# A change to a kernel

A Trainium2 kernel in raw Bass. Each change is traced through the code before it is run; then its result is given, and at the end why.

## The inputs

From the reference program:

~~~python
D_MODEL = 2048
BATCH = 1
SEQ = 256
DEPTH = 1
N_META = 16
BLOCK = 128
PAD = BLOCK - N_META
EPS = 1e-6
NEG = -1e30
FOX_HEADS = 8
FOX_HEAD_DIM = D_MODEL // 16
FOX_WIDTH = FOX_HEADS * FOX_HEAD_DIM
CONV_CH = D_MODEL // 2
CONV_K = 3
GLA_HEADS = 4
GLA_DK = D_MODEL // 16
GLA_DV = D_MODEL // 8
GLA_RANK = 16
GLA_TAU = 16.0
D_FF = D_MODEL * 11 // 4
MLP_CONV_K = 3
SPLIT_SIZES = (FOX_WIDTH, FOX_WIDTH, FOX_WIDTH, FOX_HEADS,
               CONV_CH, CONV_CH, CONV_CH,
               GLA_HEADS * GLA_DK, GLA_HEADS * GLA_DK, GLA_HEADS * GLA_DV, GLA_HEADS * GLA_DV, GLA_RANK,
               D_MODEL, D_MODEL, D_MODEL)
N_IN = sum(SPLIT_SIZES)
SPLIT_POINTS = tuple(sum(SPLIT_SIZES[:i + 1]) for i in range(len(SPLIT_SIZES) - 1))
FOX_F_START = 3 * FOX_WIDTH
kernel_name = 'hybrid_fox_shortconv_gla_block'
_drawn_inputs = setup_inputs
def setup_inputs(seed: int = 0) -> dict:
    key = jax.random.key(seed)
    ks = jax.random.split(key, 20)
    def nrm(k, shape, scale):
        return jax.random.normal(k, shape, jnp.float32) * scale
    w_in = nrm(ks[3], (DEPTH, D_MODEL, N_IN), D_MODEL ** -0.5)
    w_in = w_in.at[:, :, FOX_F_START:FOX_F_START + FOX_HEADS].multiply(0.1)
    return {
        'x': nrm(ks[0], (BATCH, SEQ, D_MODEL), 1.0),
        'meta_tokens': nrm(ks[1], (N_META, D_MODEL), 1.0),
        'norm1_g': 1.0 + nrm(ks[2], (DEPTH, D_MODEL), 0.1),
        'w_in': w_in,
        'fox_b_f': 3.0 + nrm(ks[4], (DEPTH, FOX_HEADS), 0.1),
        'gate_b': nrm(ks[5], (DEPTH, 3 * D_MODEL), 0.01),
        'conv_w': nrm(ks[6], (DEPTH, CONV_K, CONV_CH), CONV_K ** -0.5),
        'gla_w_g2': nrm(ks[7], (DEPTH, GLA_RANK, GLA_HEADS * GLA_DK), GLA_RANK ** -0.5),
        'gla_b_g': nrm(ks[8], (DEPTH, GLA_HEADS * GLA_DK), 0.1),
        'gla_norm_g': 1.0 + nrm(ks[9], (DEPTH, GLA_HEADS * GLA_DV), 0.1),
        'w_a_o': nrm(ks[10], (DEPTH, FOX_WIDTH, D_MODEL), FOX_WIDTH ** -0.5),
        'w_b_o': nrm(ks[11], (DEPTH, CONV_CH, D_MODEL), CONV_CH ** -0.5),
        'w_c_o': nrm(ks[12], (DEPTH, GLA_HEADS * GLA_DV, D_MODEL), (GLA_HEADS * GLA_DV) ** -0.5),
        'w_o': nrm(ks[13], (DEPTH, D_MODEL, D_MODEL), D_MODEL ** -0.5),
        'norm2_g': 1.0 + nrm(ks[14], (DEPTH, D_MODEL), 0.1),
        'w_up': nrm(ks[15], (DEPTH, D_MODEL, 2 * D_FF), D_MODEL ** -0.5),
        'mlp_conv_w': nrm(ks[16], (DEPTH, MLP_CONV_K, 2 * D_FF), MLP_CONV_K ** -0.5),
        'w_down': nrm(ks[17], (DEPTH, D_FF, D_MODEL), D_FF ** -0.5),
        'final_norm_g': 1.0 + nrm(ks[18], (D_MODEL,), 0.1),
    }
def setup_inputs(seed=0):
    import zlib
    import numpy as np
    out = dict(_drawn_inputs(seed))
    spreads = {}
    factors = {'fox_b_f': 50.656, 'gate_b': 24.155, 'gla_b_g': 4.522}
    for name, (base, spread) in spreads.items():
        noise = np.random.default_rng([zlib.crc32(name.encode()), seed]).standard_normal(out[name].shape)
        drawn = base * np.exp(spread * noise) if base else spread * noise
        out[name] = __import__('jax').numpy.asarray(drawn.astype(out[name].dtype))
    for name, factor in factors.items():
        out[name] = (out[name] * factor).astype(out[name].dtype)
    return out
~~~

## The kernel

This version passes the check below. Parts that the changes do not touch are left out, as marked.

~~~python
from contextlib import ExitStack
import concourse.bass as bass
from concourse import mybir
ALU = mybir.AluOpType
ACT = mybir.ActivationFunctionType
F32 = mybir.dt.float32
F32R = mybir.dt.float32r
AX_X = mybir.AxisListType.X
P = 128
EPS = 1e-6
NEG = -1e30
SLOTS = 4
LOOK = 3
KJ = 4
# ... lines 15 to 40 left out
def hybrid_layer(nc, x, meta_tokens, norm1_g, w_in, fox_b_f, gate_b, conv_w, gla_w_g2, gla_b_g,
                 gla_norm_g, w_a_o, w_b_o, w_c_o, w_o, norm2_g, w_up, mlp_conv_w, w_down,
                 final_norm_g, out):
    _, SEQ, D = x.shape
    META = meta_tokens.shape[0]
    T = META + SEQ
    KT = D // P
    FH = fox_b_f.shape[1]
    CONV_K, CH = conv_w.shape[1:]
    FW = w_a_o.shape[1]
    RANK, GK = gla_w_g2.shape[1:]
    GH = GK // P
# ... lines 53 to 59 left out
    C0 = Q0 - (CONV_K - 1)
    NC = T - C0
# ... lines 62 to 67 left out
    assert META == 2 * SB and SEQ == 2 * P and FW == CH == GV == 8 * P and DV == 2 * P and CONV_K == 3
# ... lines 69 to 81 left out
    NWC, XC = 32, 256
    BR = Phase(None, GH, [4] * 9, double=(3,))
    GT = Phase(BR, D // COLS, [4, 4, 4, 3, 3])
# ... lines 85 to 91 left out
    GT_SET = tuple(BR_SET[s] + BR.trips * BR_PER[s] for s in range(2))
# ... lines 93 to 95 left out
    with ExitStack() as ctx:
        def sem(name):
            return ctx.enter_context(nc.semaphore(name))
# ... lines 99 to 101 left out
        ps = ctx.enter_context(nc.psum_tensor("ps", [P, 8, 512], F32))
        AUX = [ps[:, 4 + b, :] for b in range(4)]
        def pset(s, n):
            return ps[:, 4:7:2, 0:n] if s == 2 else ps[:, 2 * s:2 * s + 2, 0:n]
        raw = sb("raw", [P, SLOTS, KJ * COLS])
        hi = sb("hi", [P, SLOTS, KJ * COLS], F32R)
        lo = sb("lo", [P, SLOTS, KJ * COLS], F32R)
        hT = sb("hT", [P, KT, T])
        par = sb("par", [P, 3 * KT + 3 * KT + 8 + GH])
        cvw = sb("cvw", [P, CONV_K, CH // P])
        mcw = sb("mcw", [P, CONV_K, 2 * FT])
        N2, NF, GB, GN, BG = KT, 2 * KT, 3 * KT, 6 * KT, 6 * KT + 8
        NPAR = BG + GH
        ones_r = sb("ones_r", [32 + FH, P], F32R)
        ident = sb("ident", [P, P])
# ... lines 117 to 123 left out
        g1 = sb("g1", [P, KT])
# ... lines 125 to 128 left out
        xh = sb("xh", [P, KT, T], F32R, xn_scope)
        xl = sb("xl", [P, KT, T], F32R, xn_scope)
        pro = ExitStack()
        xa = sb("xa", [P, XC], F32, pro)
        xb = sb("xb", [P, 2, D], F32, pro)
        prow = sb("prow", [P, 5, P], F32, pro)
        nw = sb("nw", [P, KT, NWC], F32, pro)
        nws = sb("nws", [P, KT, NWC], F32, pro)
        wg2 = sb("wg2", [P, GK], F32, pro)
        fsel = sb("fsel", [P, FH], F32, pro)
        msel = sb("msel", [P, META], F32, pro)
# ... lines 140 to 145 left out
        xsq = sb("xsq", [P, 2, 512], F32, pro)
        ssq = sb("ssq", [P, 9], F32, pro)
        sst = sb("sst", [P, 5, 3], F32, pro)
# ... lines 149 to 186 left out
        cc, ch = fv[:, :, 0:NC], fk[:, :, 0:NC]
# ... lines 188 to 205 left out
        mix_h = sb("mix_h", [P, KT, NQ], F32R, gtt)
        mix_l = sb("mix_l", [P, KT, NQ], F32R, gtt)
# ... lines 208 to 214 left out
        act_h = sb("act_h", [P, FT, SEQ], F32R, upt)
        act_l = sb("act_l", [P, FT, SEQ], F32R, upt)
        uu = sb("uu", [P, 2, NQ], F32, upt)
        yg = sb("yg", [P, 2, SEQ], F32, upt)
        yu = sb("yu", [P, 2, SEQ], F32, upt)
# ... lines 220 to 222 left out
        h3 = sb("h3", [P, 2, SEQ])
        hg = sb("hg", [P, 2, SEQ])
        sq3 = sb("sq3", [P, 2, SEQ])
# ... lines 226 to 228 left out
        panel_used = sem("panel_used")
        set_free = [sem("set0_free"), sem("set1_free")]
        vec = sem("vec")
        x_in = [sem(f"x_in{c}") for c in range(4)]
        xa_in, xa_ps, xa_copied, wg2_in = sem("xa_in"), sem("xa_ps"), sem("xa_copied"), sem("wg2_in")
        g1_in, g1_ps, g1_ok = sem("g1_in"), sem("g1_ps"), sem("g1_ok")
        narrow_in, narrow_ok = sem("narrow_in"), sem("narrow_ok")
        par_in = sem("par_in")
        small_in = sem("small_in")
        sp_turn = sem("sp_turn")
# ... lines 239 to 245 stand in the diff
        xg_hi, xg_lo = sem("xg_hi"), sem("xg_lo")
        narrow_ps, nrw_ready, f_abs = sem("narrow_ps"), sem("nrw_ready"), sem("f_abs")
        z_ps, z_abs, z_min, z_exp, z_log, f_log = (sem(n) for n in ("z_ps", "z_abs", "z_min", "z_exp", "z_log", "f_log"))
        gate_ready = sem("gate_ready")
# ... lines 250 to 269 left out
        def panel(buf, s):
            return buf[:, s, :].rearrange("p (j n) -> p j n", j=KJ)
# ... lines 272 to 279 left out
            return row[:, META:T].rearrange("p (c t) -> p c t", c=2)
        wi = w_in[0]
        block = ctx.enter_context(nc.Block())
        @block.sync
# ... lines 284 to 292 stand in the diff
                    sp.sem_inc(sp_turn, 1)
                s = ph.slot(q)
                sp.dma_start(panel(raw, s), w[k0 * P:(k0 + KJ) * P, bass.ds(col, COLS)].rearrange("(j p) n -> p j n", p=P)
                             ).then_inc(landed[s], 16)
            def branch_panels(i, p_, col):
                for q in range(4):
                    load(BR, i, 4 * p_ + q, wi, q * KJ, i * COLS + col)
            for i in range(BR.trips):
                for p_, col in enumerate((SC_C, SC_H, SC_B)):
                    branch_panels(i, p_, col)
                    if i + p_ == 0:
                        for at, src, rows in ((N2, norm2_g[0], KT), (NF, final_norm_g, KT),
                                              (GB, gate_b[0], 3 * KT), (GN, gla_norm_g[0], 8), (BG, gla_b_g[0], GH)):
                            sp.dma_start(prow[at:at + rows, 0, :], src.rearrange("(a b) -> a b", b=P)).then_inc(par_in, 16)
                        sp.dma_start(prow[0:CONV_K * CH // P, 1, :],
                                     conv_w[0].rearrange("k (a b) -> (k a) b", b=P)).then_inc(par_in, 16)
                        sp.dma_start(bf[:], fox_b_f[0].rearrange("(a b) -> a b", b=1)).then_inc(small_in, 16)
                        sp.wait_ge(g1_ps, 1)
                        for k in range(CONV_K):
                            sp.dma_start(prow[0:2 * FT, 2 + k, :], mlp_conv_w[0, k].rearrange("(a b) -> a b", b=P)).then_inc(par_in, 16)
                for q in range(4):
                    sp.wait_ge(lo_ready, BR.before(i, 12 + q))
                    s = BR.slot(12 + q)
                    for n, col in enumerate((GLA_Q, GLA_K)):
                        sp.dma_start(panel(raw, s)[:, :, n * P:(n + 1) * P],
                                     wi[q * KJ * P:(q + 1) * KJ * P, bass.ds(i * P + col, P)]
# ... lines 319 to 321 left out
            with sp.Fori(0, GT.trips) as i:
                for g in range(3):
                    for q in range(4):
                        load(GT, i, 4 * g + q, wi, q * KJ, i * COLS + (GATES + g * D))
                for g, w in enumerate((w_a_o, w_b_o, w_c_o)):
                    for q in range(2):
                        load(GT, i, 12 + 2 * g + q, w[0], q * KJ, i * COLS)
            with sp.Fori(0, WO.trips) as i:
                for q in range(8):
                    load(WO, i, q, w_o[0], (q % 4) * KJ, i * (2 * COLS) + (q // 4) * COLS)
            with sp.Fori(0, UP.trips) as i:
                for q in range(8):
                    load(UP, i, q, w_up[0], (q % 4) * KJ, i * COLS + (q // 4) * DFF)
            with sp.Fori(0, DN.trips) as i:
                for q in range(22):
                    load(DN, i, q, w_down[0], (q % 11) * KJ, i * (2 * COLS) + (q // 11) * COLS)
            for h in range(YP):
                for b in range(2):
                    sp.wait_ge(y_scaled, 2 * h + b + 1)
                    sp.dma_start(out[0, b * P:(b + 1) * P, h * (D // YP):(h + 1) * (D // YP)],
                                 ybuf[:, b, h * (D // YP):(h + 1) * (D // YP)]).then_inc(y_out, 16)
            sp.wait_ge(y_out, 2 * YP * 16)
        @block.gpsimd
        def _(pool):
            nc.gpsimd.memset(ident[:], 0.0).then_inc(const_set, 1)
            pool.wait_ge(const_set, 1)
            nc.gpsimd.affine_select(out=ident[:], in_=ident[:], compare_op=ALU.not_equal, fill=1.0, base=0,
# ... lines 349 to 364 left out
            for level, at in ((32, 0), (16, NA), (8, NA + 2 * P)):
                right = blocks(lmask[:, at:at + 2 * P], 2, 2 * level)[:, :, :, level:]
# ... lines 367 to 386 left out
            pool.wait_ge(g1_ok, 1)
            nc.gpsimd.tensor_tensor(nws[:], nw[:], g1[:].unsqueeze(2).broadcast_to([P, KT, NWC]), ALU.mult).then_inc(narrow_ok, 1)
        @block.scalar
        def _(act):
            def round_panel(ph, i, q):
                s = ph.slot(q)
                act.wait_ge(landed[s], ph.landed(i, q))
                act.wait_ge(panel_used, ph.before(i, q))
                nc.scalar.copy(hi[:, s, :], raw[:, s, :]).then_inc(hi_ready, 1)
# ... lines 396 to 441 stand in the diff
                        ins = nc.scalar.activation(flog[:, n * FS:(n + 1) * FS], AUX[n][0:FH, T:T + FS], ACT.Abs, bias=bf[:, 0:1])
                    ins.then_inc(f_abs, 1)
# ... lines 444 to 455 stand in the diff
            def mixers(i, q):
                if q == 0:
                    act.wait_ge(b_ready, i + 1)
                    nc.scalar.activation(bh[:], ball[:, bass.ds(i, 1), :].rearrange("p a t -> p (a t)"),
# ... lines 460 to 473 left out
                if q == 8:
                    act.wait_ge(kd_ps, i + 1)
                    nc.scalar.copy(kdtok0[:], AUX[0][0:META, 0:P])
                    nc.scalar.copy(kdtok[:], AUX[0][:, P:2 * P]).then_inc(kdtok_ready, 1)
                if q == 11:
                    act.wait_ge(gv_ps, i + 1)
                    nc.scalar.copy(gvt[:].rearrange("p c v -> p (c v)"), AUX[2][:, 0:2 * DV])
                    nc.scalar.copy(gvt0[:], AUX[3][0:META, 0:DV]).then_inc(gvt_ready, 1)
                if q == 13:
                    act.wait_ge(st0_ps, i + 1)
                    nc.scalar.copy(state[:, 0, :], AUX[3][:, 0:DV]).then_inc(st0_ready, 1)
                if q == 15:
                    act.wait_ge(go_ps, i + 1)
                    nc.scalar.activation(osq[:], ps[:, 5:8:2, Q0:T], ACT.Square)
# ... lines 488 to 491 left out
                if q == 17:
                    act.wait_ge(vt_ps, i + 1)
                    nc.scalar.copy(vtok[:].rearrange("p c h d -> p (c h d)"), AUX[2])
                    nc.scalar.copy(vtok0[:].rearrange("p h d -> p (h d)"), AUX[1][0:META, 0:2 * P]).then_inc(vtok_ready, 1)
# ... lines 496 to 498 left out
                if q == 21:
                    act.wait_ge(ctok_ps, i + 1)
                    nc.scalar.copy(ctok[:].rearrange("p b h -> p (b h)"), AUX[2][:, 0:2 * FH])
                    nc.scalar.copy(ctok0[:], AUX[2][0:QM, 2 * FH:3 * FH]).then_inc(ctok_copied, 1)
                if q in (22, 23):
                    h = q - 22
                    act.wait_ge(smax_ready, i * 2 + (h + 1))
                    for rows, a, b, t in ((P, 0, T, 0), (P, T, T + META + P, 1), (QM, T + META + P, 432, 2)):
                        ins = nc.scalar.activation(sc[0:rows, h, a:b], sc[0:rows, h, a:b], ACT.Exp,
                                                   bias=nmax[0:rows, h, t:t + 1], accum_out=psum_row[0:rows, h, t:t + 1])
# ... lines 509 to 512 left out
                if q in (26, 28):
# ... lines 514 to 517 left out
                    nc.scalar.copy(pt[:], AUX[0][:, 0:384])
                    nc.scalar.copy(pt0[:], AUX[2][0:META, 0:2 * P + QM]).then_inc(pt_copied, 1)
                if q == 27:
                    act.wait_ge(oc_full, i + 1)
                    nc.scalar.copy(bo_h[:, 2, bass.ds(i * 2, 2), :], sil[:]).then_inc(oc_hi, 1)
                if q == 30:
                    act.wait_ge(pv_ps, i * 2 + 2)
# ... lines 525 to 531 stand in the diff
                        mixers(i, q - SCQ)
                    elif i > 0:
                        mixers(i - 1, q + MXQ)
                    if q == SCQ - 1:
                        act.wait_ge(ob_full, i + 1)
                        nc.scalar.copy(bo_h[:, 1, bass.ds(i * 2, 2), :], cy).then_inc(ob_hi, 1)
            def gate_trip(i, first):
                for q in range(GT.n):
                    round_panel(GT, i, q + LOOK)
                    if first and q < SCQ:
                        mixers(BR.trips - 1, q + MXQ)
                    if first and q == 1:
                        nc.scalar.activation(warm[:], ones[:, 0:1], ACT.Sigmoid)
                    if q in (3, 7, 11):
                        g = q // 4
                        act.wait_ge(set_free[g % 2], i * 3 + (GT_SET[g % 2] + (1 + g // 2)))
                        for n in range(2):
                            ins = nc.scalar.activation(gate[:, g, n, :], gate[:, g, n, :], ACT.Sigmoid,
                                                       bias=par[:, bass.ds(i * 2 + (GB + g * KT + n), 1)])
                        ins.then_inc(gate_ready, 1)
                    if q == GT.n - 1:
                        act.wait_ge(mix_full, i + 1)
                        nc.scalar.copy(mix_h[:, bass.ds(i * 2, 2), :], mixf[:]).then_inc(mix_hi, 1)
# ... lines 555 to 557 left out
            with act.Fori(0, WO.trips) as i:
                for q in range(WO.n):
                    round_panel(WO, i, q + LOOK)
                    if q % 4 == 3:
                        pair = q // 4
                        act.wait_ge(set_free[pair], i + (WO_SET[pair] + 1))
                        nc.scalar.activation(osqm[:], hT[:, bass.ds(i * 4 + 2 * pair, 2), Q0:T], ACT.Square).then_inc(h2_squared, 1)
                        for n in range(2):
                            ins = nc.scalar.activation(xh[:, bass.ds(i * 4 + (2 * pair + n), 1), 0:NQ].rearrange("p a t -> p (a t)"),
                                                       hT[:, bass.ds(i * 4 + (2 * pair + n), 1), Q0:T].rearrange("p a t -> p (a t)"),
                                                       ACT.Copy, scale=par[:, bass.ds(i * 4 + (N2 + 2 * pair + n), 1)])
                        ins.then_inc(h2_hi, 1)
            def up_trip(i, first):
                for q in range(UP.n):
                    round_panel(UP, i, q + LOOK)
# ... lines 573 to 578 left out
                    if q == UP.n - 1:
                        act.wait_ge(act_full, i + 1)
                        nc.scalar.copy(act_h[:, bass.ds(i * 2, 2), :], yu[:]).then_inc(act_hi, 1)
# ... lines 582 to 584 left out
            def down_trip(i, last):
                for q in range(DN.n):
                    if not (last and q + LOOK >= DN.n):
                        round_panel(DN, i, q + LOOK)
                    if last and q == 2:
                        nc.scalar.activation(warm[:], ones[:, 0:1], ACT.Sqrt)
                    if q % 11 == 10:
                        pair = q // 11
                        act.wait_ge(set_free[pair], i + (DN_SET[pair] + 1))
                        nc.scalar.activation(sq3[:], h3[:], ACT.Square).then_inc(h3_squared, 1)
# ... lines 595 to 604 left out
        def _(dve):
            chain = [0, 0, 0]
            def link(ins):
                chain[2] += 1
                ins.then_inc(vec, 1)
# ... lines 610 to 620 left out
            def split_panel(ph, i, q):
                s = ph.slot(q)
                dve.wait_ge(hi_ready, ph.panel(i, q) + 1)
                nc.vector.tensor_tensor(lo[:, s, :], raw[:, s, :], hi[:, s, :].bitcast(F32),
                                        ALU.subtract).then_inc(lo_ready, 1)
# ... lines 626 to 636 left out
            def evacuate(dst, ph, i, q, st, n, a=0):
                pair_done(ph, i, q)
                r = rs1[:, a:a + n].unsqueeze(1).broadcast_to([P, 2, n])
                nc.vector.tensor_tensor(dst, pset(st, n), r, ALU.mult).then_inc(set_free[st], 1)
# ... lines 641 to 644 left out
            nc.vector.tensor_reduce(fsel[:], ident[:].rearrange("p (j r) -> p r j", r=NWC)[:, 0:FH, :], AX_X, ALU.add).then_inc(sel_ready, 1)
            nc.vector.tensor_reduce(msel[:], ident[:].rearrange("p (c m) -> p m c", m=META), AX_X, ALU.add).then_inc(sel_ready, 1)
            nc.vector.memset(sst[:], 1.0)
# ... lines 648 to 651 left out
            link(nc.vector.memset(subs(every[:])[:, :, 0:1], 1.0))
            dve.wait_ge(xa_ps, 1)
            for n in range(2):
                ins = nc.vector.tensor_copy(hT[:, n:KT:2, 0:META],
                                            ps[:, 1, n * P:(n + 1) * P].rearrange("p (c m) -> p c m", m=META))
# ... lines 657 to 680 stand in the diff
                    link(nc.vector.tensor_copy(sst[0:META, 3, 2:3], ps[0:META, 3, 0:1]))
                    linked(0)
# ... lines 683 to 689 stand in the diff
                    link(nc.vector.scalar_tensor_tensor(out=sst[:, 4, :], in0=sst[:, 4, :], scalar=-0.5, in1=sst[:, 0, :],
                                                        op0=ALU.mult, op1=ALU.mult))
                    linked(0)
                    link(nc.vector.scalar_tensor_tensor(out=sst[:, 2, :], in0=sst[:, 4, :], scalar=1.5, in1=sst[:, 2, :],
                                                        op0=ALU.add, op1=ALU.mult))
                    linked(0)
                    nc.vector.tensor_scalar(diag[:, 0:META], ident[:, 0:META], sst[:, 2, 2:3], None, ALU.mult)
# ... lines 697 to 710 stand in the diff
                        nc.vector.tensor_scalar(fmin[:, n * FS:(n + 1) * FS], AUX[n][0:FH, T:T + FS], bf[:, 0:1], 0.0, ALU.add, ALU.min)
                    for g in range(GH):
# ... lines 713 to 719 stand in the diff
                    dve.wait_ge(z_log, 1)
                    for g in range(GH):
                        for a, b in ((0, META), (META, META + P), (META + P, T)):
                            ins = nc.vector.tensor_tensor_scan(ball[:, g, a:b], zall[:, g, a:b], lall[:, g, a:b], 0.0, ALU.add, ALU.subtract)
# ... lines 724 to 728 left out
            def mixers(i, q):
# ... lines 730 to 732 left out
                if q == 14:
                    dve.wait_ge(st1_ready, i + 1)
                    link(nc.vector.memset(cst[:].bitcast(F32), 0.0))
                    for h in range(2):
                        ins = nc.vector.tensor_scalar(cneg[:, h, :], crow[:], ident[0:FH, bass.ds(i * 2 + h, 1)], -1.0,
# ... lines 738 to 759 left out
                if q == 5:
# ... lines 761 to 764 left out
                    for n, dst in ((1, kl), (0, ql)):
                        ins = nc.vector.tensor_tensor(dst[:, LV - 1, 0:META], last8, gqk[:, n, 0:META], ALU.mult)
                        if n:
                            link(ins)
                        ins = nc.vector.tensor_tensor(dst[:, :, META:T], ql[:, :, META:T],
# ... lines 770 to 867 left out
                if q == 30:
                    dve.wait_ge(oa_hi, i + 1)
                    nc.vector.tensor_tensor(bo_l[:, 0, bass.ds(i * 2, 2), :], ps[:, 5:8:2, Q0:T],
                                            bo_h[:, 0, bass.ds(i * 2, 2), :].bitcast(F32), ALU.subtract).then_inc(oa_lo, 1)
                if q == 3:
                    pair_done(BR, i, q + SCQ)
                    nc.vector.tensor_tensor(gqk[:, 1, :], ps[:, 1, 0:T], rs1[:], ALU.mult)
                    nc.vector.scalar_tensor_tensor(out=gqk[:, 0, Q0:T], in0=ps[:, 0, Q0:T], scalar=float(P) ** -0.5, in1=rs1[:, Q0:T],
                                                   op0=ALU.mult, op1=ALU.mult).then_inc(set_free[0], 1)
                if q == 19:
                    pair_done(BR, i, q + SCQ)
                    nc.vector.scalar_tensor_tensor(out=fq[:, :, Q0:T], in0=pset(0, NQ), scalar=float(P) ** -0.5,
                                                   in1=rs1[:, Q0:T].unsqueeze(1).broadcast_to([P, 2, NQ]),
                                                   op0=ALU.mult, op1=ALU.mult).then_inc(set_free[0], 1)
                if q in (7, 11, 15, 23):
# ... lines 883 to 891 stand in the diff
                    link(nc.vector.tensor_tensor(cc, cc, ch, ALU.mult))
                if q == 9:
                    linked(0)
                    for k in range(CONV_K):
                        for n in range(2):
                            tap = cvw[:, k, bass.ds(i * 2 + n, 1)]
                            if k == 0:
                                ins = nc.vector.tensor_scalar(cy[:, n, :], cc[:, n, 0:NQ], tap, None, ALU.mult)
                            else:
                                ins = nc.vector.scalar_tensor_tensor(out=cy[:, n, :], in0=cc[:, n, k:k + NQ], scalar=tap,
# ... lines 902 to 907 left out
                if q == SCQ - 1:
                    pair_done(BR, i, q)
                    nc.vector.tensor_tensor(cy, cy, pset(2, NQ), ALU.mult).then_inc(ob_full, 1)
                    dve.wait_ge(ob_hi, i + 1)
                    nc.vector.tensor_tensor(bo_l[:, 1, bass.ds(i * 2, 2), :], cy,
# ... lines 913 to 919 stand in the diff
                        mixers(i, q - SCQ)
                    elif i > 0:
                        mixers(i - 1, q + MXQ)
                    if q < SCQ:
                        conv_branch(i, q)
            straight_done()
            def gate_trip(i, first):
                if not first:
                    trip(1)
                for q in range(GT.n):
                    split_panel(GT, i, q + LOOK)
                    if first and q < SCQ:
                        mixers(BR.trips - 1, q + MXQ)
                    if q in (3, 7, 11):
                        g = q // 4
                        evacuate(gate[:, g], GT, i, q, g % 2, NQ, Q0)
# ... lines 936 to 964 left out
            with dve.Fori(0, WO.trips) as i:
                for q in range(WO.n):
                    split_panel(WO, i, q + LOOK)
                    if q % 4 == 3:
                        pair = q // 4
                        at = bass.ds(i * 4 + 2 * pair, 2)
                        pair_done(WO, i, q)
                        nc.vector.tensor_tensor(hT[:, at, Q0:T], hT[:, at, Q0:T], pset(pair, NQ), ALU.add).then_inc(set_free[pair], 1)
# ... lines 973 to 977 left out
                        for n in range(2):
                            one = bass.ds(i * 4 + (2 * pair + n), 1)
                            ins = nc.vector.scalar_tensor_tensor(
                                out=xl[:, one, 0:NQ], in0=hT[:, one, Q0:T], scalar=par[:, bass.ds(i * 4 + (N2 + 2 * pair + n), 1)],
                                in1=xh[:, one, 0:NQ].bitcast(F32), op0=ALU.mult, op1=ALU.subtract)
                        ins.then_inc(h2_lo, 1)
            def up_trip(i, first):
                trip(5)
                for q in range(UP.n):
                    split_panel(UP, i, q + LOOK)
# ... lines 988 to 1002 left out
                    if q % 4 == 3:
# ... lines 1004 to 1009 left out
                        for k in range(CONV_K):
                            for n in range(2):
                                tap = mcw[:, k, bass.ds(i * 2 + (half * FT + n), 1)]
                                if k == 0:
                                    ins = nc.vector.tensor_scalar(y[:, n, :], uu[:, n, 0:SEQ], tap, None, ALU.mult)
                                else:
                                    ins = nc.vector.scalar_tensor_tensor(out=y[:, n, :], in0=uu[:, n, k:k + SEQ], scalar=tap,
# ... lines 1017 to 1039 left out
            def down_trip(i, first, last):
                trip(1 if last else 4)
                for q in range(DN.n):
                    if not (last and q + LOOK >= DN.n):
                        split_panel(DN, i, q + LOOK)
# ... lines 1045 to 1048 left out
                    if q % 11 == 10:
                        pair = q // 11
                        pair_done(DN, i, q)
                        nc.vector.tensor_tensor(h3[:], hT[:, bass.ds(i * 4 + 2 * pair, 2), META:T], pset(pair, SEQ),
# ... lines 1053 to 1056 left out
                        for n in range(2):
                            ins = nc.vector.tensor_tensor(sqsum[:, 0:SEQ], sqsum[:, 0:SEQ], sq3[:, n, :], ALU.add)
# ... lines 1059 to 1070 left out
            link(nc.vector.tensor_scalar(tokst[:, 0, :], ps[:, 6:8, 0], 1.0 / D, EPS, ALU.mult, ALU.add))
# ... lines 1072 to 1091 left out
        def _(pe):
            def use_panel(ph, i, q, st, moving, n, first, last, skip=0):
                pe.wait_ge(lo_ready, ph.panel(i, q) + 1)
                s = ph.slot(q)
                for m in range(2):
                    a = 0 if m else skip
                    acc = pset(st, n)[:, m, a:]
                    for j in range(KJ):
# ... lines 1100 to 1103 left out
                        ins = nc.tensor.matmul(acc, w_lo, mh, start=False, stop=last and j == KJ - 1)
# ... lines 1105 to 1109 left out
            def keep_warm(n, bank):
                for _ in range(n):
                    nc.tensor.matmul(ps[:, bank, 0:P], ident[:], ident[:], start=True, stop=True)
            keep_warm(8, 3)
            pe.wait_ge(g1_in, 16)
            nc.tensor.transpose(ps[:, 2, 0:KT], prow[0:KT, 4, :], ident[0:KT, 0:KT]).then_inc(g1_ps, 1)
            pe.wait_ge(xa_in, 16)
# ... lines 1117 to 1160 stand in the diff
                    pe.wait_ge(par_ok, 1)
                    for n in range(2):
                        nc.tensor.matmul(AUX[n][0:FH, T:T + FS], fsel[:], nrw[:, n * FS:(n + 1) * FS], start=True, stop=True)
                    for g in range(GH):
                        nc.tensor.matmul(AUX[g][:, 0:T], wg2[:, g * P:(g + 1) * P], nrw[:], start=True, stop=True).then_inc(z_ps, 1)
            def gla_state_parts(i, q):
                if q == 7:
                    pe.wait_ge(kd_ready, i + 1)
                    nc.tensor.transpose(AUX[0][0:META, 0:P], kd[:, 0:META], ident[:])
                    nc.tensor.transpose(AUX[0][:, P:2 * P], kd[:, META:META + P], ident[:]).then_inc(kd_ps, 1)
                if q == 8:
                    pe.wait_ge(off_ready, i + 1)
                    for n, bank, at, skip in ((1, 1, 0, 0), (0, 1, 2 * P, 64), (2, 2, 0, 0), (3, 2, 2 * P, 0)):
                        for c in range(2):
                            tok = META + c * P
                            w = P - skip
                            nc.tensor.matmul(AUX[bank][:, at + c * w:at + (c + 1) * w], kl[:, n, tok:tok + P],
# ... lines 1178 to 1180 left out
                if q == 10:
                    pe.wait_ge(off_masked, i + 1)
                    pe.wait_ge(set_free[1], i * BR_PER[1] + (BR_SET[1] + 2))
                    for e in range(2):
                        for c in range(2):
                            nc.tensor.transpose(AUX[2][:, c * DV + e * P:c * DV + (e + 1) * P],
                                                gv[:, e, META + c * P:META + (c + 1) * P], ident[:])
                        ins = nc.tensor.transpose(AUX[3][0:META, e * P:(e + 1) * P], gv[:, e, 0:META], ident[:])
# ... lines 1189 to 1199 left out
            def gla_output(i):
# ... lines 1201 to 1203 left out
                for e in range(2):
                    o = AUX[1 + 2 * e]
                    cols = slice(e * P, (e + 1) * P)
                    ins = nc.tensor.matmul(o[:, 0:META], gvt0[:, cols], att[0:META, 0:META], start=True, stop=True)
                    for c in range(2):
                        tok = slice(META + c * P, META + (c + 1) * P)
                        nc.tensor.matmul(o[:, tok], gvt[:, c, cols], att[:, tok], start=True, stop=False)
                        ins = nc.tensor.matmul(o[:, tok], state[:, c, cols], qe[:, tok], start=False, stop=True)
                ins.then_inc(go_ps, 1)
            def fox_scores(i):
# ... lines 1214 to 1217 left out
                for h in range(2):
                    S = AUX[1 + 2 * h]
                    for at, q_at, keys in ((0, META + P, T), (T, META, META + P)):
                        nc.tensor.matmul(S[:, at:at + keys], fq[:, h, q_at:q_at + P], fk[:, h, 0:keys], start=True, stop=False)
                        nc.tensor.matmul(S[:, at:at + keys], ones_r[:], cst[:, h, 0:keys], start=False, stop=True)
                    at = T + META + P
                    nc.tensor.matmul(S[:, at:at + META], ones_r[:], cst[:, h, 0:META], start=True, stop=False)
                    nc.tensor.matmul(S[:, at:at + META], fq[:, h, Q0:Q0 + P], fk[:, h, 0:META], start=False,
                                     stop=True).then_inc(score_ps, 1)
                for c in range(2):
                    nc.tensor.transpose(AUX[2][:, c * FH:(c + 1) * FH], crow[:, META + c * P:META + (c + 1) * P],
                                        ident[0:FH, 0:FH])
                nc.tensor.transpose(AUX[2][0:QM, 2 * FH:3 * FH], crow[:, Q0:META], ident[0:FH, 0:FH]).then_inc(ctok_ps, 1)
            def fox_transposes(i, h):
# ... lines 1232 to 1237 left out
                nc.tensor.transpose(AUX[0][:, 0:P], sc[:, h, META + P:T], ident[:])
                nc.tensor.transpose(AUX[0][:, P:2 * P], sc[:, h, META:META + P], ident[:])
                nc.tensor.transpose(AUX[0][:, 2 * P:3 * P], sc[:, h, t1 + META:t1 + META + P], ident[:])
                nc.tensor.transpose(AUX[2][0:META, 0:P], sc[:, h, 0:META], ident[:])
                nc.tensor.transpose(AUX[2][0:META, P:2 * P], sc[:, h, t1:t1 + META], ident[:])
                nc.tensor.transpose(AUX[2][0:META, 2 * P:2 * P + QM], sc[0:QM, h, t1 + META + P:t1 + 2 * META + P],
                                    ident[0:QM, 0:QM]).then_inc(pt_ps, 1)
# ... lines 1245 to 1253 left out
            def mixers(i, q):
# ... lines 1255 to 1260 left out
                if q == 16:
                    pe.wait_ge(go_copied, i + 1)
                    pe.wait_ge(set_free[0], i * BR_PER[0] + (BR_SET[0] + 3))
                    for h in range(2):
                        for c in range(2):
                            nc.tensor.transpose(AUX[2][:, (2 * c + h) * P:(2 * c + h + 1) * P],
                                                fv[:, h, META + c * P:META + (c + 1) * P], ident[:])
                        ins = nc.tensor.transpose(AUX[1][0:META, h * P:(h + 1) * P], fv[:, h, 0:META], ident[:])
# ... lines 1269 to 1278 left out
            window = [(C0, NC), (C0, NC), (Q0, NQ)] + [(0, T)] * 4 + [(Q0, NQ)] * 2
            for i in range(BR.trips):
                for q in range(BR.n):
# ... lines 1282 to 1294 left out
                    use_panel(BR, i, q, st, x_window((q % 4) * KJ, a, n), n, q % 4 == 0, q % 4 == 3, Q0 if pair == 3 else 0)
# ... lines 1296 to 1301 left out
            def gate_trip(i, first):
                for q in range(GT.n):
                    if q < 12:
                        g, kq = q // 4, q % 4
                        st, before = g % 2, g // 2
                        mv = x_window(kq * KJ, Q0, NQ)
                        last = 3
                    else:
                        g, kq = (q - 12) // 2, q % 2
                        st, before = (g + 1) % 2, 1 + (g + 1) // 2
                        mv = (lambda g, k0: lambda j: (bo_h[:, g, k0 + j, :], bo_l[:, g, k0 + j, :]))(g, kq * KJ)
# ... lines 1313 to 1315 left out
                    if first and q == 12:
                        pe.wait_ge(oa_lo, BR.trips)
                    use_panel(GT, i, q, st, mv, NQ, kq == 0, kq == last)
                    if first and q < SCQ:
                        mixers(BR.trips - 1, q + MXQ)
# ... lines 1321 to 1323 left out
            with pe.Fori(0, WO.trips) as i:
                for q in range(WO.n):
# ... lines 1326 to 1329 left out
                    use_panel(WO, i, q, st, (lambda k0: lambda j: (mix_h[:, k0 + j, :], mix_l[:, k0 + j, :]))(kq * KJ),
                              NQ, kq == 0, kq == 3)
            def up_trip(i, first):
                for q in range(UP.n):
# ... lines 1334 to 1338 left out
                    use_panel(UP, i, q, st, x_window(kq * KJ, 0, NQ), NQ, kq == 0, kq == 3)
                    if first and q == 1:
                        pe.wait_ge(h2sq_sum, KT)
# ... lines 1342 to 1345 left out
            def transpose_rows(pair, count):
# ... lines 1347 to 1349 left out
                for b in range(2):
                    for n in range(2):
                        ins = nc.tensor.transpose(AUX[pair][:, b * COLS + n * P:b * COLS + (n + 1) * P],
                                                  hg[:, n, b * P:(b + 1) * P], ident[:])
                ins.then_inc(yt_ps, 1)
            def down_trip(i, first, last=False):
                for q in range(DN.n):
# ... lines 1357 to 1361 left out
                    use_panel(DN, i, q, st, (lambda k0: lambda j: (act_h[:, k0 + j, :], act_l[:, k0 + j, :]))(kq * KJ),
                              SEQ, kq == 0, kq == 10)
# ... lines 1364 to 1398 left out
~~~

## The check

Each version is built for the chip and then run in the instruction-level simulator with its race detector on. The run must end, and the outputs must be finite and agree with the reference within bounds. A version can fail by a data race, a semaphore race, a deadlock, NaN or inf, wrong values, a read of memory that it has not written, or a refusal by the build. The simulator fills memory that was never written with NaN and refuses most reads of bytes that still belong to an earlier tile. The race detector takes semaphore waits and drains, with what follows from them, as order. Queue order serves between TensorE's matmuls and transposes, except in the row-tile case below; on another engine it does not order a compute instruction's write after an earlier compute instruction's read, whatever the distance. It also counts as data races, when nothing orders them, two engines on one PSUM bank and 32-partition quadrant, reads included; two matmuls from different row tiles of one tiling mode into one bank and quadrant; and two Pool instructions in which different Q7 cores both read or both write the same 16 partitions, the cores being counted from each operand's start partition. A wait on an engine's compute instruction covers its earlier compute instructions. Most reads of SBUF or PSUM bytes last written under another tensor's name are refused, padding included.

## Change 1, to the kernel above

~~~diff
--- before.py
+++ after.py
@@ -239,7 +239,7 @@
         const_set, mask_step = sem("const_set"), sem("mask_step")
         narrow_zero = sem("narrow_zero")
         par_t, par_ok = sem("par_t"), sem("par_ok")
-        xt_ps, xt_copied, x_squared = sem("xt_ps"), sem("xt_copied"), sem("x_squared")
+        xt_ps, xt_copied, xt_copied_act, x_squared = sem("xt_ps"), sem("xt_copied"), sem("xt_copied_act"), sem("x_squared")
         msum_ps, stat_inv, stat_root, diag_ready, rs1_ps, rs1_ready = (
             sem(n) for n in ("msum_ps", "stat_inv", "stat_root", "diag_ready", "rs1_ps", "rs1_ready"))
         sel_ready = sem("sel_ready")
@@ -284,9 +284,6 @@
         def _(sp):
             sp.dma_start(prow[0:KT, 4, :], norm1_g[0].rearrange("(a b) -> a b", b=P)).then_inc(g1_in, 16)
             sp.dma_start(xa[:], meta_tokens.rearrange("m (c n) -> c m n", n=XC)).then_inc(xa_in, 16)
-            for c in range(4):
-                cols = slice(c * KJ * P, (c + 1) * KJ * P)
-                sp.dma_start(xb[:, :, cols], x[0, :, cols].rearrange("(b p) n -> p b n", p=P)).then_inc(x_in[c], 16)
             def load(ph, i, q, w, k0, col):
                 sp.wait_ge(lo_ready, ph.before(i, q))
                 if k0 == 0:
@@ -396,46 +393,56 @@
             def pair_done(ph, i, q):
                 act.wait_ge(panel_used, ph.panel(i, q) + 1)
             act.sem_inc(hi_ready, SLOTS)
+            for c in range(4):
+                cols = slice(c * KJ * P, (c + 1) * KJ * P)
+                act.dma_start(xb[:, :, cols], x[0, :, cols].rearrange("(b p) n -> p b n", p=P)).then_inc(x_in[c], 16)
             act.wait_ge(const_set, 3)
             nc.scalar.activation(warm[:], ones[:, 0:1], ACT.Sqrt)
             act.wait_ge(g1_ps, 1)
             nc.scalar.copy(g1[:], ps[:, 2, 0:KT]).then_inc(g1_ok, 1)
-            act.wait_ge(g1_ok, 1)
-            def square_input(c):
+            act.wait_ge(xa_in, 16)
+            nc.scalar.activation(xsq[:, 0, 0:XC], xa[:], ACT.Square, accum_out=ssq[:, 8:9]).then_inc(x_squared, 1)
+            def square_input(n):
+                c, b = n // 2, n % 2
                 act.wait_ge(x_in[c], 16)
-                for b in range(2):
-                    if c:
-                        act.wait_ge(x_squared, 2 * c + b - 1)
-                    nc.scalar.activation(xsq[:, b, :], xb[:, b, c * 512:(c + 1) * 512], ACT.Square,
-                                         accum_out=ssq[:, 4 * b + c:4 * b + c + 1]).then_inc(x_squared, 1)
+                act.wait_ge(x_squared, max(1, n))
+                nc.scalar.activation(xsq[:, (n + 1) % 2, :], xb[:, b, c * 512:(c + 1) * 512], ACT.Square,
+                                     accum_out=ssq[:, 4 * b + c:4 * b + c + 1]).then_inc(x_squared, 1)
             def round_input(pair):
-                act.wait_ge(xt_copied, pair + 1)
+                if pair % 2:
+                    act.wait_ge(xt_copied_act, pair // 2 + 1)
+                else:
+                    act.wait_ge(xt_copied, pair // 2 + 1)
                 for kt in (2 * pair, 2 * pair + 1):
                     ins = nc.scalar.activation(xh[:, kt, :], hT[:, kt, :], ACT.Copy, scale=g1[:, kt:kt + 1])
                 ins.then_inc(xg_hi, 1)
+            square_input(0)
+            act.wait_ge(g1_ok, 1)
+            act.wait_ge(xa_copied, 1)
             for c in range(4):
-                square_input(c)
-                if c == 0:
-                    act.wait_ge(xa_copied, 1)
+                act.wait_ge(xt_ps, 2 * c + 2)
+                nc.scalar.copy(hT[:, 4 * c + 2:4 * c + 4, META:T], ps[:, 6:8, 0:SEQ]).then_inc(xt_copied_act, 1)
                 round_input(2 * c)
                 round_input(2 * c + 1)
-                if c:
-                    round_panel(BR, 0, c - 1)
-            act.wait_ge(xa_in, 16)
-            act.wait_ge(x_squared, 7)
-            nc.scalar.activation(xsq[:, 0, 0:XC], xa[:], ACT.Square, accum_out=ssq[:, 8:9]).then_inc(x_squared, 1)
+                round_panel(BR, 0, c)
             def first_branch(q):
                 if q == 0:
+                    for n in range(1, 4):
+                        square_input(n)
+                if q == 1:
+                    for n in range(4, 8):
+                        square_input(n)
+                if q == 2:
                     act.wait_ge(stat_inv, 1)
                     nc.scalar.activation(sst[:, 2, :], sst[:, 1, :], ACT.Sqrt).then_inc(stat_root, 1)
-                if q == 2:
+                if q == 5:
                     act.wait_ge(par_t, 1)
                     nc.scalar.copy(par[:, N2:], AUX[0][:, N2:NPAR])
                     nc.scalar.copy(cvw[:].rearrange("p k a -> p (k a)"), AUX[0][:, NPAR:NPAR + NCV])
                     nc.scalar.copy(mcw[:].rearrange("p k a -> p (k a)"), AUX[0][:, NPAR + NCV:NPAR + NCV + CONV_K * 2 * FT]
                                    ).then_inc(par_ok, 1)
                     act.wait_ge(par_ok, 1)
-                if q == 5:
+                if q == 7:
                     act.wait_ge(small_in, 16)
                     act.wait_ge(z_min, 1)
                     for n in range(2):
@@ -444,12 +451,12 @@
                     for g in range(GH):
                         ins = nc.scalar.activation(lall[:, g, :], AUX[g][:, 0:T], ACT.Abs, bias=par[:, BG + g:BG + g + 1])
                     ins.then_inc(z_abs, 1)
-                if q == 6:
+                if q == 8:
                     act.wait_ge(f_abs, 1)
                     nc.scalar.activation(flog[:], flog[:], ACT.Exp, scale=-1.0)
                     act.wait_ge(z_abs, 1)
                     nc.scalar.activation(lall[:], lall[:], ACT.Exp, scale=-1.0).then_inc(z_exp, 1)
-                if q == 7:
+                if q == 9:
                     act.wait_ge(z_exp, 1)
                     nc.scalar.activation(flog[:], flog[:], ACT.Ln, bias=ones[0:FH, 0:1]).then_inc(f_log, 1)
                     nc.scalar.activation(lall[:], lall[:], ACT.Ln, bias=ones[:, 0:1]).then_inc(z_log, 1)
@@ -525,7 +532,8 @@
                     nc.scalar.copy(bo_h[:, 0, bass.ds(i * 2, 2), :], ps[:, 5:8:2, Q0:T]).then_inc(oa_hi, 1)
             for i in range(BR.trips):
                 for q in range(BR.n):
-                    round_panel(BR, i, q + LOOK)
+                    if i + q > 0:
+                        round_panel(BR, i, q + LOOK)
                     if i == 0 and q < SCQ:
                         first_branch(q)
                     if q >= SCQ:
@@ -657,24 +665,20 @@
             ins.then_inc(xa_copied, 1)
             def copy_input(pair):
                 dve.wait_ge(xt_ps, pair + 1)
-                at = 4 + 2 * (pair % 2)
-                nc.vector.tensor_copy(hT[:, 2 * pair:2 * pair + 2, META:T], ps[:, at:at + 2, 0:SEQ]).then_inc(xt_copied, 1)
+                nc.vector.tensor_copy(hT[:, 2 * pair:2 * pair + 2, META:T], ps[:, 4:6, 0:SEQ]).then_inc(xt_copied, 1)
             def split_input(pair):
                 dve.wait_ge(xg_hi, pair + 1)
                 for kt in (2 * pair, 2 * pair + 1):
                     ins = nc.vector.scalar_tensor_tensor(out=xl[:, kt, :], in0=hT[:, kt, :], scalar=g1[:, kt:kt + 1],
                                                          in1=xh[:, kt, :].bitcast(F32), op0=ALU.mult, op1=ALU.subtract)
                 ins.then_inc(xg_lo, 1)
-            copy_input(0)
-            for pair in range(1, KT // 2):
-                copy_input(pair)
-                split_input(pair - 1)
-                if pair in (5, 7):
-                    split_panel(BR, 0, (pair - 5) // 2)
-            split_input(KT // 2 - 1)
-            split_panel(BR, 0, 2)
+            for c in range(4):
+                copy_input(2 * c)
+                split_input(2 * c)
+                split_input(2 * c + 1)
+                split_panel(BR, 0, c)
             def first_branch(q):
-                if q == 0:
+                if q == 1:
                     dve.wait_ge(x_squared, 9)
                     link(nc.vector.tensor_reduce(sst[:, 3, 0:2], ssq[:, 0:8].rearrange("p (b c) -> p b c", b=2), AX_X, ALU.add))
                     dve.wait_ge(msum_ps, 1)
@@ -683,7 +687,7 @@
                     link(nc.vector.tensor_scalar(sst[:, 0, :], sst[:, 3, :], 1.0 / D, EPS, ALU.mult, ALU.add))
                     linked(0)
                     nc.vector.reciprocal(sst[:, 1, :], sst[:, 0, :]).then_inc(stat_inv, 1)
-                if q == 1:
+                if q == 2:
                     dve.wait_ge(stat_root, 1)
                     link(nc.vector.tensor_tensor(sst[:, 4, :], sst[:, 2, :], sst[:, 2, :], ALU.mult))
                     linked(0)
@@ -697,14 +701,14 @@
                     for b in range(2):
                         ins = nc.vector.tensor_scalar(diag[:, META + b * P:META + (b + 1) * P], ident[:], sst[:, 2, b:b + 1], None, ALU.mult)
                     ins.then_inc(diag_ready, 1)
-                if q == 2:
+                if q == 4:
                     dve.wait_ge(rs1_ps, 1)
                     nc.vector.tensor_copy(rs1[:], AUX[3][:, 0:T]).then_inc(rs1_ready, 1)
                     dve.wait_ge(rs1_ready, 1)
-                if q == 4:
+                if q == 5:
                     dve.wait_ge(narrow_ps, 1)
                     nc.vector.tensor_tensor(nrw[:], AUX[1][:, 0:T], rs1[:], ALU.mult).then_inc(nrw_ready, 1)
-                if q == 5:
+                if q == 6:
                     dve.wait_ge(z_ps, 2)
                     dve.wait_ge(small_in, 16)
                     for n in range(2):
@@ -713,7 +717,7 @@
                         dve.wait_ge(z_ps, g + 1)
                         ins = nc.vector.tensor_scalar(zall[:, g, :], AUX[g][:, 0:T], par[:, BG + g:BG + g + 1], 0.0, ALU.add, ALU.min)
                     ins.then_inc(z_min, 1)
-                if q == 8:
+                if q == 10:
                     dve.wait_ge(z_min, 1)
                     dve.wait_ge(f_log, 1)
                     nc.vector.tensor_tensor_scan(crow[:], fmin[:], flog[:], 0.0, ALU.add, ALU.subtract).then_inc(c_ready, 1)
@@ -883,9 +887,10 @@
                     dst, a, n = {7: (gv[:], 0, T), 11: (fv[:], 0, T), 15: (fk[:], 0, T), 23: (gr, Q0, NQ)}[q]
                     evacuate(dst, BR, i, q + SCQ, (q // 4) % 2, n, a)
             def conv_branch(i, q):
-                if q in (3, 7):
-                    dst = cc if q == 3 else ch
-                    evacuate(dst, BR, i, q, q // 4, NC, C0)
+                if q == (3 if i else 4):
+                    evacuate(cc, BR, i, 3, 0, NC, C0)
+                if q == 7:
+                    evacuate(ch, BR, i, 7, 1, NC, C0)
                 if q == 8:
                     dve.wait_ge(set_free[1], i * BR_PER[1] + (BR_SET[1] + 1))
                     dve.wait_ge(set_free[0], i * BR_PER[0] + (BR_SET[0] + 1))
@@ -913,7 +918,8 @@
                                             bo_h[:, 1, bass.ds(i * 2, 2), :].bitcast(F32), ALU.subtract).then_inc(bo_lo, 1)
             for i in range(BR.trips):
                 for q in range(BR.n):
-                    split_panel(BR, i, q + LOOK)
+                    if i + q > 0:
+                        split_panel(BR, i, q + LOOK)
                     if i == 0 and q < SCQ:
                         first_branch(q)
                     if q >= SCQ:
@@ -1117,44 +1123,51 @@
             for n in range(2):
                 ins = nc.tensor.transpose(ps[:, 1, n * P:(n + 1) * P], xa[:, n * P:(n + 1) * P], ident[:])
             ins.then_inc(xa_ps, 1)
-            keep_warm(4, 3)
-            for pair in range(KT // 2):
-                if pair % 2 == 0:
-                    pe.wait_ge(x_in[pair // 2], 16)
-                if pair >= 2:
-                    pe.wait_ge(xt_copied, pair - 1)
-                for kt in (2 * pair, 2 * pair + 1):
-                    cols = slice(kt * P, (kt + 1) * P)
-                    for b in range(2):
-                        ins = nc.tensor.transpose(AUX[kt % 4][:, b * P:(b + 1) * P], xb[:, b, cols], ident[:])
-                ins.then_inc(xt_ps, 1)
-                keep_warm(3, 3)
-            keep_warm(4, 3)
+            def input_chunk(c):
+                pe.wait_ge(x_in[c], 16)
+                if c:
+                    pe.wait_ge(xt_copied, c)
+                for pair in (2 * c, 2 * c + 1):
+                    if c and pair % 2:
+                        pe.wait_ge(xt_copied_act, c)
+                    for kt in (2 * pair, 2 * pair + 1):
+                        cols = slice(kt * P, (kt + 1) * P)
+                        for b in range(2):
+                            ins = nc.tensor.transpose(AUX[kt % 4][:, b * P:(b + 1) * P], xb[:, b, cols], ident[:])
+                    ins.then_inc(xt_ps, 1)
+            keep_warm(2, 3)
+            input_chunk(0)
+            pe.wait_ge(x_squared, 1)
+            pe.wait_ge(sel_ready, 2)
+            keep_warm(3, 2)
+            nc.tensor.matmul(ps[0:META, 3, 0:1], msel[:], ssq[:, 8:9], start=True, stop=True).then_inc(msum_ps, 1)
+            keep_warm(5, 2)
+            input_chunk(1)
+            keep_warm(3, 2)
             def first_branch(q):
-                if q == 0:
-                    pe.wait_ge(x_squared, 9)
-                    pe.wait_ge(sel_ready, 2)
-                    nc.tensor.matmul(ps[0:META, 3, 0:1], msel[:], ssq[:, 8:9], start=True, stop=True).then_inc(msum_ps, 1)
-                if q == 1:
+                if q < 2:
+                    input_chunk(q + 2)
+                if q == 4:
                     pe.wait_ge(par_in, 144)
-                    pe.wait_ge(xt_copied, KT // 2)
+                    pe.wait_ge(xt_copied, 4)
+                    pe.wait_ge(xt_copied_act, 4)
                     nc.tensor.transpose(AUX[0][:, 0:NPAR], prow[0:NPAR, 0, :], ident[0:NPAR, 0:NPAR])
                     nc.tensor.transpose(AUX[0][:, NPAR:NPAR + NCV], prow[0:NCV, 1, :], ident[0:NCV, 0:NCV])
                     for k in range(CONV_K):
                         at = NPAR + NCV + k * 2 * FT
                         ins = nc.tensor.transpose(AUX[0][:, at:at + 2 * FT], prow[0:2 * FT, 2 + k, :], ident[0:2 * FT, 0:2 * FT])
                     ins.then_inc(par_t, 1)
-                if q == 2:
+                if q == 5:
                     pe.wait_ge(diag_ready, 1)
                     nc.tensor.matmul(AUX[3][:, 0:T], ones[:], diag[:], start=True, stop=True).then_inc(rs1_ps, 1)
-                if q == 3:
+                if q == 5:
                     pe.wait_ge(narrow_ok, 1)
                     for k in range(KT // 4):
                         for j in range(4):
                             ins = nc.tensor.matmul(AUX[1][NWC * j:NWC * (j + 1), 0:T], nws[:, 4 * j + k, :], hT[:, 4 * j + k, :],
                                                    start=k == 0, stop=k == KT // 4 - 1, tile_position=(0, NWC * j))
                     ins.then_inc(narrow_ps, 1)
-                if q == 4:
+                if q == 6:
                     pe.wait_ge(nrw_ready, 1)
                     pe.wait_ge(wg2_in, 64)
                     pe.wait_ge(rs1_ready, 1)
~~~

### Trace

1. Hunks in order.
 - Semaphores: `xt_copied_act` is new.
 - SP: the four `xb` loads leave this queue.
 - ACT prologue: it issues the `xb` loads (`x_in[c]`) and squares `xa` first. `square_input(n)` is now per half chunk. ACT copies banks 6 and 7 into `hT`, and rounds panels 0 to 3.
 - ACT `first_branch`: squares at q 0 and 1, root at 2, `par` at 5, abs at 7, exp at 8, ln at 9. The loop skips `round_panel` at i = q = 0.
 - DVE: it copies banks 4 and 5 only and splits panels 0 to 3 in the prologue. The statistics move to q 1, `diag` to 2, `rs1` to 4, `nrw` to 5, `zall` to 6 and the scans to 10. `cc` is evacuated at q 4 in trip 0. The loop skips `split_panel` at i = q = 0.
 - PE: `input_chunk(0)`, the `msum` matmul into bank 3, then chunk 1. Chunks 2 and 3 go to q 0 and 1, the `par` transposes to 4, `diag` and narrow to 5, z to 6. The warm-up matmuls after `msum` use bank 2.

2. DMA on the ACT queue. A plain copy may be issued from ACT as HWDGE. Each `x_in[c]` receives one 16, and its readers wait for 16. `xb` is read by PE and by ACT only after that wait. Closed.

3. `xsq` slots. The `xa` square writes slot 0 and makes `x_squared` 1. n=0 uses slot 1 and waits 1. n=1 uses slot 0 and waits 1, which covers the `xa` square. n=2 uses slot 1 and waits 2, which covers n=0. n=7 uses slot 0 and waits 7. The total is 1 + 8 = 9, matching `dve.wait_ge(x_squared, 9)`. In-queue writes to one slot are thus ordered by semaphore.

4. Input transposes. Chunk 0 writes banks 4 to 7, with `xt_ps` 1 and 2. DVE `copy_input(0)` waits 1 and reads banks 4 and 5. ACT waits 2 and reads banks 6 and 7. Chunk 1 waits `xt_copied` 1 before bank 4 and `xt_copied_act` 1 before bank 6. Chunk 3 waits 3 and 3. For c=3, DVE waits `xt_ps` 7 and ACT waits 8. No engine pair meets on a bank.

5. `hT`, `xh`, `xl`. Even pairs are rounded after `xt_copied` pair//2+1, and odd ones after the ACT copy's own semaphore. The META columns are behind `xa_copied` 1. `split_input` waits `xg_hi` pair+1, whose ACT instruction follows ACT's wait for the copy, so DVE may read the half that ACT wrote. Closed by `dve.wait_ge(xg_hi, pair + 1)`.

6. `g1` and bank 2. `keep_warm(3, 2)` writes the bank from which ACT copied `g1`. PE first waits `x_squared` 1, raised by an ACT compute instruction issued after that copy, and a wait on a compute instruction covers its engine's earlier compute instructions. `round_input` reads `g1` after `act.wait_ge(g1_ok, 1)`. No conflict.

7. Panel counts. The prologue handles panels 0 to 3 on both engines. At q=1, `round_panel` and `split_panel` take panel 4. Nothing is skipped or doubled, and four slots hold panels 0 to 3. Panel 4 needs PE to release panel 0, which depends on chunks 0 and 1 at most. The PE waits on `xg_lo` stand in left-out lines, so their exact counts cannot be checked.

8. Is there a cycle? DVE q=1 needs `x_squared` 9 (ACT q=1) and `msum_ps` (PE prologue). ACT q=2 needs `stat_inv` (DVE q=1). DVE q=2 needs `stat_root`. DVE q=4 needs `rs1_ps` from PE q=5. PE q=5 needs panel 5, split at DVE q=2, and `diag_ready` from DVE q=2. DVE q=5 needs `narrow_ps` (PE 5), and PE 6 needs `nrw_ready` (DVE 5) and `par_ok` (ACT 5). ACT 5 needs `par_t` (PE 4). ACT 7 needs `z_min` (DVE 6), and DVE 10 needs `f_log` (ACT 9). Every arrow goes to work already reachable, so the printed lines show no cycle.

9. AUX banks. `par` in bank 4 is read by ACT at q 5, and PE waits `par_ok` before z overwrites bank 4. `rs1` in bank 7 is read before `rs1_ready`, awaited at PE q 6. `narrow` in bank 5 is read before `nrw_ready`. In order.

10. Bank 3. The PE prologue writes `ps[0:META, 3, 0:1]` and raises `msum_ps`. DVE reads it in `first_branch(1)`: `tensor_copy(sst[0:META, 3, 2:3], ps[0:META, 3, 0:1])`. The next writer of bank 3 is set 1, since `pset(1, n)` is `ps[:, 2:4, 0:n]`. `evacuate(ch, BR, i, 7, 1, NC, C0)` shows that panels 4 to 7 fill set 1. So panel 4, m=1, starts bank 3 with a fresh accumulation on all partitions, quadrant 0 included.
 What puts the DVE read before it? Before the change, PE q=2 waited `diag_ready`, a later DVE instruction than the read, so panel 4 was safe. Now `diag_ready` is awaited at PE q=5.

11. Other PE waits up to panel 4. `use_panel` waits `lo_ready` for panel 4. DVE raises that in `split_panel(BR, 0, 4)` at q=1, and the loop calls `split_panel` before `first_branch(1)`, so it precedes the read. Panel 5's split, at DVE q=2, would cover it, one panel too late. Chunks 2 and 3 wait `xt_copied` and `xt_copied_act` of 2 and 3, all prologue work. `first_branch(4)`, wherever it stands relative to `use_panel`, waits `par_in`, `xt_copied` 4 and `xt_copied_act` 4, again earlier work. The read itself increments only `vec` through `link`. A DVE instruction after it increments `stat_inv`, awaited by ACT at q=2, after ACT has rounded panels 4 and 5. ACT's `hi_ready` for panel 4 precedes it too.
 Nothing printed orders the DVE read before PE panel 4. DVE may be held by `x_squared` 9, which needs four ACT squares issued after ACT rounds panel 4. Left-out PE lines before `use_panel` could hold a wait, but the old code did not need one there.

12. The PSUM page of the Trainium skill says that a TensorE write and a VectorE read in one bank and quadrant collide. Here the same word is also overwritten, so a late read would take a partial sum as the meta statistic.

13. `cc` at q 4 in trip 0 needs `rs1`, which `first_branch(4)` has just set, and `pair_done` of panel 3. `ch` at 7 is unchanged. How `cc` overlays the prologue tensors is in left-out lines.

14. Ranking. Steps 10 and 11 give a missing order that exists on every schedule for a detector working from semaphores. It comes early, in trip 0. The remaining doubt is an unseen wait on PE before panel 4. The forecast is a data race on PSUM bank 3 between the DVE read of the meta sum and the first matmuls of panel 4.

Verdict before the run: it fails with a data race (chance of passing: 17 in 100).

### Result

The version failed with a data race.

~~~text
PsumBankConflict: PSUM bank conflict (core 0): DVE READ(ps) and the earlier PE WRITE(ps) both use PSUM bank 3, partitions 0-31, and nothing orders them: the earlier instruction is PE instruction #177 and engine DVE is only synchronized with PE instructions through #105.
Prior Instruction I-4608 :  PE Matmult out=[dt.float32@ps_set+1536:[[4096, 128], [1, 260]]] in=[dt.float32r@xh_set+828:[[4352, 128], [1, 260]], dt.float32r@lo_set+896:[[4096, 128], [1, 128]]] start_tensor_calc=False stop_tensor_calc=False tile_size=(128, 128) tile_position=(0, 0)  update:S[panel_used]++1
Current Instruction I-2540 : DVE TensorCopy wait:S[msum_ps]>=1 out=[dt.float32@sst_set+11:[[15, 16], [1, 1]]] in=[dt.float32@ps_set+1536:[[4096, 16], [1, 1]]]  update:S[vec]++1
~~~

## Trying a fix

Steps 10 and 11 found this fault: PE #177, at `ps_set+1536` with the panel's `xh` and `lo` operands, is the bank 3 half of panel 4, unordered with the DVE TensorCopy behind `msum_ps`. PE has to wait for `stat_inv`, which covers the read, before that panel.

~~~diff
--- before.py
+++ after.py
@@ -1148,4 +1148,6 @@
                 if q < 2:
                     input_chunk(q + 2)
+                if q == 3:
+                    pe.wait_ge(stat_inv, 1)
                 if q == 4:
                     pe.wait_ge(par_in, 144)
~~~

At q 3 the wait precedes panel 4 wherever `first_branch` stands beside `use_panel`. `stat_inv` comes from a DVE instruction after the bank 3 read. It needs ACT and DVE work of q 1, which asks PE only for chunks 2 and 3, `msum` and the release of panel 0, so no cycle is seen. The risk left is a second fault hidden behind the first, in the moved steps or in the overlay under `cc`. Chance of passing: 80 in 100.

The patched version passed the check.

The run confirms the order and shows no second fault; the patched version was not run on a chip. The wait cures the fault. It holds panel 4 until every square of the input is done, but so would any order after that read, which itself stands behind `dve.wait_ge(x_squared, 9)`. `stat_inv` is one choice: any wait before panel 4 that covers the read, and whose increment does not itself need PE work that stands behind the wait, would serve. The forecast's list of what this asks of PE is too short: the ACT and DVE prologues also need chunks 0 and 1 and the transposes behind `g1_ps` and `xa_ps`. All of these stand earlier in PE's queue, so no cycle follows.

## Why change 1 failed

The decider is a checker rule: a TensorE write and a VectorE read of one PSUM bank and quadrant need an order between them. In the passing kernel `pe.wait_ge(diag_ready, 1)` at PE q = 2 gave that order two panels before bank 3 was rewritten.

A chip is exposed too. By the Trainium skill's page on PSUM, such a pair raises `PSUM_COLLISION` when the two accesses overlap in time, and colliding reads mostly return wrong data. A read that comes after the write takes the panel's partial sum, as step 12 says.

The trace in hindsight. The forecast was right. Steps 10 and 11 decided it: "Now `diag_ready` is awaited at PE q=5" and "Panel 5's split, at DVE q=2, would cover it, one panel too late".

Step 11 left open whether left-out PE lines before `use_panel` hold a wait. The message settles it: the write ran before the read, so no PE wait held it behind that read. Step 7's "depends on chunks 0 and 1 at most" rests on unprinted order: if `first_branch(0)` comes before the panel, chunk 2 comes first as well. The unseen `xg_lo` counts of step 7 and the unseen overlay of `cc` in step 13 raised no error in the patched version.

To carry over. When a wait such as `diag_ready` moves later on PE, list every earlier DVE access that it covered. For each one in PSUM, check that some wait before the next matmul into that bank and quadrant still covers it. A panel semaphore raised just before the read does not cover it.
